# A change to a kernel

A Trainium2 kernel in raw Bass. Each change is traced through the code before it is run; then its result is given, and at the end why.

## The inputs

From the reference program:

~~~python
D_MODEL = 1024
BATCH = 1
SEQ = 512
DEPTH = 2
GRID_W = 64
CTX_LEN = 256
N_MIXERS = 2
N_ATTN_LAYERS = (DEPTH + N_MIXERS - 1) // N_MIXERS
N_RET_LAYERS = DEPTH // N_MIXERS
HEAD_DIM = 64
N_HEADS = D_MODEL // HEAD_DIM
N_KV_HEADS = N_HEADS // 4
GQA_GROUP = N_HEADS // N_KV_HEADS
WINDOW = 128
ATTN_BLOCK = 128
ATTN_PROJ = (N_HEADS + 2 * N_KV_HEADS) * HEAD_DIM
RET_HEADS = D_MODEL // 256
RET_QK_DIM = D_MODEL // RET_HEADS
RET_V_DIM = 2 * D_MODEL // RET_HEADS
RET_VWIDTH = 2 * D_MODEL
RET_CHUNK = 128
RET_PROJ = 2 * D_MODEL + 2 * RET_VWIDTH
D_FF = -(-8 * D_MODEL // (3 * 256)) * 256
ROPE_BASE = 10000.0
EPS = 1e-6
NEG_INF = -1e30
N_GROUPS = 4
GROUP_W = D_MODEL // N_GROUPS
HEADS = 4
HEAD_DIM_2 = GROUP_W // HEADS
CHUNK = 128
DIFF_QK = HEAD_DIM_2 // 2
ROT_HALF = DIFF_QK // 2
ROPE_THETA = 10000.0
Q_BLOCK = 128
D_FF_2 = 2816
G_AU, G_AV, G_BX, G_BB, G_BC, G_CF, G_DQ, G_DK, G_DV = range(9)
IN_COLS = 9 * GROUP_W
KV_COL0 = G_DK * GROUP_W
def setup_inputs(seed=0):
    out = dict(first_inputs(seed))
    for name, value in second_inputs(seed + 1).items():
        if name != "x":
            out[name + "_2"] = value
    return out
def setup_inputs(seed=0):
    import zlib
    import numpy as np
    out = dict(_drawn_inputs(seed))
    spreads = {}
    factors = {'norm1_g': 6.986,
     'norm2_g': 5.839,
     'attn_q_norm': 8.0,
     'attn_k_norm': 8.0,
     'attn_sink': 8.0,
     'ret_gn_g': 8.0,
     'norm1_g_2': 5.331,
     'norm2_g_2': 26.606,
     'gmlp_bs_2': 64.0,
     'lambda_q1_2': 41.89,
     'lambda_k1_2': 5.937,
     'lambda_q2_2': 119.643,
     'lambda_k2_2': 8.0,
     'subln_g_2': 200.0,
     'final_g_2': 23.787,
     'gmlp_ws_2': 2.704}
    for name, (base, spread) in spreads.items():
        noise = np.random.default_rng([zlib.crc32(name.encode()), seed]).standard_normal(out[name].shape)
        drawn = base * np.exp(spread * noise) if base else spread * noise
        out[name] = jnp.asarray(drawn.astype(out[name].dtype))
    for name, factor in factors.items():
        out[name] = (out[name] * factor).astype(out[name].dtype)
    return out
~~~

## The kernel

This version passes the check below. Parts that the changes do not touch are left out, as marked.

~~~python
from contextlib import ExitStack
import concourse.bass as bass
from concourse import mybir
import numpy as np
ALU = mybir.AluOpType
ACT = mybir.ActivationFunctionType
F32 = mybir.dt.float32
F32R = mybir.dt.float32r
BF16 = mybir.dt.bfloat16
AX = mybir.AxisListType.X
P = 128
D = 1024
KT = D // P
S = 512
L = 256
T = S + L
# ... lines 17 to 33 left out
ALL = ((0, S, 0), (S, T, 1))
# ... lines 35 to 49 left out
    def up(self, name, event, by=1):
        h = self.handle(name)
        self.n[name] += by
        self.values[name, event] = self.n[name]
        return h, by
# ... lines 55 to 63 left out
def halves_order(l, ch):
    js = range(plain(l, ch), CHUNKS[l][ch])
    out = []
    for j in js:
        if j == js[0]:
            out += [(j, 1), (j, 2), (j, 6), (j, 7), (j, 5)]
        elif j < js[-1]:
# ... lines 71 to 96 left out
class Weights:
    def __init__(self):
        self.units, self.first = plan_units()
        self.keys, self.place, self.before, self.pairs = [], {}, {}, []
# ... lines 101 to 106 left out
        u = 0
        while u < len(self.units):
            if u in plain_to:
                l, ch = plain_to[u]
                up = self.first["up", l, ch]
                for j, i in halves_order(l, ch):
                    self.put((up + 2 * j, i), 1)
                self.pairs += range(u, self.first["down", l, ch], 2)
                u = self.first["down", l, ch]
            else:
                self.put(u, 2)
                u += 1
        self.order = {k: n for n, k in enumerate(self.keys)}
# ... lines 120 to 126 stand in the diff
        self.batch, done = {}, 0
        for n, key in enumerate(self.keys):
            end = max(done, n + 1)
            behind = self.narrow[key]
            while key not in in_norm and end < len(self.keys) and type(self.keys[end]) is int:
                b = self.before[self.keys[end]]
                if b is not None and (behind is None or self.order[b] > self.order[behind]):
                    break
                end += 1
            self.batch[key], done = self.keys[done:end], end
    def put(self, key, width):
        self.narrow_at += self.narrow_at % width
        s = self.narrow_at % 4
# ... lines 140 to 146 left out
        self.before[key] = max(held)[1] if held else None
# ... lines 148 to 162 left out
class Memory:
    def __init__(self, nc, ctx, W):
# ... lines 165 to 167 left out
        self.X = t("X", [P, KT, T])
        self.HH = t("HH", [P, KT, T], F32R)
        self.HI6 = self.top - 8 * T
        self.HL = t("HL", [P, KT, T], F32R)
# ... lines 172 to 184 left out
        self.ONE = t("ONE", [P, P])
# ... lines 186 to 189 left out
        self.PS = [ctx.enter_context(nc.psum_tensor(f"PS{b}", [P, 1024], F32)) for b in range(4)]
# ... lines 191 to 214 left out
        return self.WL[:, at:at + self.W.size(key)]
    def raw(self, key):
        if type(key) is int:
            return self.WR[key % 3][:, 0:self.W.size(key)]
        u, i = key
        if i in (3, 5, 6):
            return self.SF[(5, 6, 3).index(i)][:, :]
        tile, at = {1: (u, 0), 2: (u, H), 7: (u + 1, 0), 4: (u + 1, H)}[i]
        return self.WR[tile % 3][:, at:at + H]
    def first_ada(self, stage):
        self.AR0 = []
        for i, at in enumerate(FIRST_ADA):
            self.top = stage + at
# ... lines 228 to 233 stand in the diff
        self.XH = t("XH", [P, 3, 4, Q], F32R)
        split = self.top
        self.XL = t("XL", [P, 3, 4, Q], F32R)
        self.D2 = t("D2", [P, 5, 2, T], F32R)
        self.AT = [t(f"AT{i}", [P, D]) for i in range(2)]
        wide = self.top
        self.CB = t("CB", [P, 2, D])
        self.SF = [t(f"SF{i}", [P, H]) for i in range(3)]
        self.top = split
        self.XF = t("XF", [P, 3, 4, Q])
        self.top = stage + 12 * 1024
        self.D1 = t("D1", [P, 2, 8, S], F32R)
        self.top = stage + 12 * 1024
        self.D3 = t("D3", [P, 8, 2, T], F32R)
        tiles = [self.D2 if l in HALVED else self.D3 if segments(l) == ALL else self.D1 for l in range(4)]
# ... lines 249 to 257 left out
        self.TT = [t(f"TT{i}", [P, T]) for i in range(5)]
        self.RS = t("RS", [P, T])
        self.RI = t("RI", [P, T])
# ... lines 261 to 365 left out
def segments(l):
    return ALL if l in (0, 2) else IMG
def groups(tag):
    if tag in ("1b", "3b", "final"):
        return (0, L, 0), (L, S, 0)
    return ALL if tag == "3a" else ALL[::-1]
# ... lines 372 to 382 left out
def square_place(M, tag, k):
    return M.SQ4[k - 4] if tag == "1b" else M.WK[k % 2]
# ... lines 385 to 395 left out
    return M.NORM[tag in ("1a", "2a", "3a", "final")][:2]
# ... lines 397 to 400 left out
    return M.NORM[tag in ("1a", "2a", "3a", "final")][2][(KT * g + k) % 5][:, 0:b - a]
def mean_place(ps, tag):
    return ps[0] if tag in ("1a", "2a", "3a") else ps[2]
QK = (8, 9, 0, 1, 2, 3, 4, 5, 6, 7)
# ... lines 405 to 459 left out
                at["up", ch, j] = tiles
# ... lines 461 to 470 left out
def tensor_program(PE, M, on, FIRST):
    PS, HH, HL, WH, WL = M.PS, M.HH, M.HL, M.hi, M.lo
    def product(u, dst, src, nk, segs, after=None, ready=None, between=None):
        PE.wait_ge(*on("w_lo", u))
        if after:
            PE.wait_ge(*on(*after))
        hi, lo = src
        for k in range(nk):
            if between:
                between(k)
            if ready:
                PE.wait_ge(*on(ready[0], (*ready[1:], k)))
            for i, (w, h) in enumerate(((WH, hi), (WH, lo), (WL, hi))):
                for a, b, _ in segs:
                    mm = PE.matmul(dst[:, a:b], w(u)[:, k * P:(k + 1) * P], h[:, k, a:b],
                                   start=(k == 0 and i == 0), stop=(k == nk - 1 and i == 2))
        mm.then_inc(*on.up("product", u))
    def product_tiles(u, dst, tiles, segs):
        for k in tiles:
            for i, (w, h) in enumerate(((WH, HH), (WH, HL), (WL, HH))):
# ... lines 491 to 495 left out
    def product_groups(u, dst, tag, between):
        for g, (a, b, _) in enumerate(groups(tag)):
            side = ((0, 2), *((k, k + 1) for k in range(2, KT - 2)), (KT - 2, KT))
            for k0, k1 in side if g == context_first(tag) else ((0, KT),):
                for v in range(2):
                    if g == 0 and k0 == 0:
                        PE.wait_ge(*on("w_lo", u + v))
                    for k in range(k0, k1):
                        between(g, v, k)
                        if v == 0:
                            PE.wait_ge(*on("h_lo", (tag, g, k)))
                        for i, (w, h) in enumerate(((WH, HH), (WH, HL), (WL, HH))):
# ... lines 508 to 524 left out
    def mean_part(tag, g, i):
        a, b, _ = groups(tag)[g]
        left = KT - alone(tag)
        PE.wait_ge(*(on("squared", (tag, alone(tag) + i - 1, g)) if i else on("square_summed", piece(tag, alone(tag) - 1, g))))
        t = square_place(M, tag, alone(tag) + i - 1)[:, a:b] if i else M.WK[2][:, a:b]
        mm = PE.matmul(mean_place(PS, tag)[:, a:b], M.ONE[:, :], t, start=(i == 0), stop=(i == left))
# ... lines 531 to 533 left out
        left = KT - alone(tag)
        last = len(tail_tiles(tag)[1])
        if g == 1 and v == 0 and k == 2:
            for i in range(left + 1 if context_first(tag) else left - last + 1):
                mean_part(tag, 0, i)
        if g == 1 and v == 0 and k == TAIL_AT and not context_first(tag):
            for i in range(left - last + 1, left + 1):
                mean_part(tag, 0, i)
    def beside_head(tag):
        def between(g, v, k):
            at = (3, 5) if context_first(tag) else (2, 3)
            if g == 0 and v == 0 and k in at:
                left = KT - alone(tag)
                last = len(tail_tiles(tag)[1])
# ... lines 548 to 554 stand in the diff
            for v in range(2):
                for k in range(k0, k1):
                    if v == 0:
# ... lines 558 to 563 stand in the diff
                                           start=(k == 0 and i == 0), stop=(k == KT - 1 and i == 2))
                if k1 == KT:
                    mm.then_inc(*on.up("product", u + v))
    def product_rows(u, nk, k0, width, tiles, dst, first, last, ready=None, paired=False, event=None, between=None, done=True):
        PE.wait_ge(*on("w_lo", u))
        for at in range(nk * len(tiles)):
            if between:
                between(at)
            k, m = (at // len(tiles), tiles[at % len(tiles)]) if ready else (at % nk, tiles[at // nk])
            if ready and m == tiles[0]:
                PE.wait_ge(*on(ready[0], (*ready[1:], k0 + k)))
            for i, (h, w) in enumerate(((HH, WH), (HH, WL), (HL, WH))):
                mm = PE.matmul(dst(m), h[:, k0 + k, m * P:(m + 1) * P], w(u)[:, k * width:(k + 1) * width],
                               start=(first and k == 0 and i == 0 and not (paired and m % 2)),
# ... lines 578 to 585 left out
            if half == 0 and before is not None:
                PE.wait_ge(*on("ada_copied", before))
            for q in range(4):
                mm = PE.matmul(M.acc[32 * q:32 * q + 32, :], M.CAC[:, l // 2, 4 * half + q, :], buf[half][:, q, :],
                               start=(half == 0), stop=(half == 1))
            mm.then_inc(*on.up("ada_sum", (l, nb, half)))
    def ada_turn(l, nb, ev):
        PE.wait_ge(*on("ada_copied", (l, nb)))
        for s in range(4):
            c = FIRST_PARTS[nb] * 8 + 2 * s
            mm = PE.matmul(M.tr[:, c:c + 2], ev[:, s * P:(s + 1) * P], M.SEL[:, :],
                           start=True, stop=True)
        mm.then_inc(*on.up("ada_turned", (l, nb)))
# ... lines 599 to 609 stand in the diff
        if k == 1:
            first_part(2)
# ... lines 612 to 618 stand in the diff
        if l == 0:
            PE.wait_ge(*on("o_lo", (5, 1)))
        if l:
            product_pair(u, PS, segs, ("mix_lo", l), between)
        for n in range(2 * (l > 0), KT - 2):
            product(u + n, PS[n % 2], (HH, HL), KT, segs, ("x_out", (l, n - 2)) if n > 1 else None)
        product_tail(u + KT - 2, (HH, HL), KT, f"{l}b", [("x_out", (l, n)) for n in (KT - 4, KT - 3)])
    def halves(l, ch):
        up, nj, c0 = FIRST["up", l, ch], CHUNKS[l][ch], start(l, ch)
        js = range(plain(l, ch), nj)
        moving = {1: (HH[:, 0:4, 0:Q], HL[:, 0:4, 0:Q]), 2: (HH[:, 4:8, 0:Q], HL[:, 4:8, 0:Q]),
                  3: (HH[:, 4:8, Q:T], HL[:, 4:8, Q:T]), 4: (HH[:, 0:4, Q:T], HL[:, 0:4, Q:T]),
                  5: (M.XH[:, 0], M.XL[:, 0]), 6: (M.XH[:, 1], M.XL[:, 1]), 7: (M.XH[:, 2], M.XL[:, 2])}
        for j, i in halves_order(l, ch):
# ... lines 633 to 637 left out
            if i == 1:
                if j - 2 in js:
                    PE.wait_ge(*(on("up_half", (l, jj - 2, 1)) if l == 0 else on("kept", (l, jj - 2, 3))))
                elif ch and s == 0:
                    PE.wait_ge(*on("x_down", (l, ch - 1, KT - 2)))
                elif ch == 0 and s:
# ... lines 644 to 646 left out
            if i == 7:
                if j - 2 in js:
                    PE.wait_ge(*on("joined", (l, jj - 2, 4)))
                elif ch:
# ... lines 651 to 668 left out
    def feed_forward(l):
        segs = segments(l)
        gate = "gate_taken" if l < 2 else "gate_taken_conv"
        D = M.DH[l], M.DL[l]
        for ch, nj in enumerate(CHUNKS[l]):
            up, down, c0 = FIRST["up", l, ch], FIRST["down", l, ch], start(l, ch)
            for j in range(plain(l, ch)):
# ... lines 676 to 678 left out
                elif ch:
# ... lines 680 to 685 left out
                product(up + 2 * j, gate_place(PS, jj), (HH, HL), KT, segs, free[0] if jj > 1 else None)
                product(up + 2 * j + 1, PS[1], (HH, HL), KT, segs, free[1])
# ... lines 688 to 701 left out
        u, nk, segs = FIRST["down", l, ch], CHUNKS[l][ch], segments(l)
# ... lines 703 to 716 left out
    def context_mean(k):
        if k == 5:
            PE.wait_ge(*on("context_squared", 0))
            PE.matmul(mean_place(PS, "2a")[:, S:T], M.ONE[:, :], M.WK[2][:, S:T], start=True, stop=True).then_inc(
                *on.up("mean_square", ("2a", 0)))
    def attention():
        u = FIRST["qkv"]
        buf = (flat(M.aV, 0, 8).rearrange("p (a n) -> p a n", a=4), M.aAR)
        def square_sum(p):
            PE.wait_ge(*on("q_squared", QK[p]))
            PE.wait_ge(*on("rms", ("q", QK[p - 1])) if p else on("table", "attention"))
            for a, b, _ in ALL:
                mm = PE.matmul(PS[2][:, a:b], M.aBD[:, :], M.aSQ[:, a:b], start=True, stop=True)
            mm.then_inc(*on.up("q_square_sum", QK[p]))
        def beside(p, at, squares_at, turn_at):
            if at == squares_at and p != 1:
# ... lines 733 to 742 stand in the diff
            ada_sum(0, A0 + QK[p], buf, (0, A0 + QK[p] - 1))
        for half in range(2):
            product_rows(u + 10 + half, 4, 4 * half, L, range(6), lambda m: v_place(PS, m), half == 0, half == 1, None, True,
                         (lambda m: ("v_rows", m // 2) if m in (1, 3) else None) if half else None,
                         None if half else lambda at: beside(9, at, 6, 14))
        PE.wait_ge(*on("aV", 1))
        for step in range(HEADS + LAG + 2):
            i = step
            if i < HEADS:
                b, n = i // 16, i % 16
                kh, ps = M.aK[:, 2 * (n // 8) + n % 2, :, :], PS[n % 2]
                if n == 0:
                    PE.wait_ge(*on("q_stacked", (b, 1)))
# ... lines 756 to 765 left out
            if 0 <= i < HEADS:
                PE.wait_ge(*on("a_prob", i))
                if i == 0:
                    PE.wait_ge(*on("aID", 0))
                    PE.wait_ge(*on("rms", ("q", QK[-1])))
# ... lines 771 to 791 left out
    def retention():
        for h in range(4):
# ... lines 794 to 797 left out
            product(u + 2, bank(PS, 0), (HH, HL), KT, IMG, out(2))
            product(u + 3, bank(PS, 2), (HH, HL), KT, IMG, out(3))
            product(u + 4, bank(PS, 1), (HH, HL), KT, IMG)
            product(u + 5, bank(PS, 3), (HH, HL), KT, IMG)
# ... lines 802 to 817 left out
            if h < 3:
                product(u + 10, bank(PS, 0), (HH, HL), KT, IMG, ("rV_raw", (h, 4)))
# ... lines 820 to 840 left out
            product(u + 11, bank(PS, 2), (HH, HL), KT, IMG, ("rV_raw", (h, 5)), None,
                    lambda k: variance() if k == (4 if h < 3 else 0) else None)
            if h < 3:
                product(u + 12, PS[3], (HH, HL), KT, ALL)
                product(u + 13, PS[2], (HH, HL), KT, ALL, ("r_gated", (h, 3)))
# ... lines 846 to 873 left out
    def mixers(l):
        segs = segments(l)
# ... lines 876 to 881 left out
        for g, tiles in enumerate((range(4, 6), range(4)) if l == 2 else (range(4),)):
            for v in range(2):
                product_rows(u + v, 4, 4 * v, L, tiles, place, v == 0, v == 1, ("h_lo", f"{l}a", g), True, None,
                             image_mean if g == 0 and v == 0 else None, l == 3 or g == 1)
        mixed = [PS[3], PS[2]]
        for p in range(ROWS_AT):
            z = MIX[p]
            if z == 12 and l == 3:
                PE.wait_ge(*on("h_lo", ("3a", 1, KT - 1)))
# ... lines 891 to 899 left out
            product(u + mix_place(p), PS[p % 2], (HH, HL), KT, segs if z < 12 else ALL,
# ... lines 901 to 925 left out
        def fourier(step):
# ... lines 927 to 929 left out
            elif step == 1:
                for m in (2, 3):
                    features(m, ("dft_copied", (l, m - 2)))
            elif step in (2, 3):
# ... lines 934 to 938 left out
            elif step == 4 and n > S:
                for m in (4, 5):
                    features(m, ("mix_lo", (l, m, 0)))
            elif step == 5 and n > S:
# ... lines 943 to 999 left out
    for nb in range(2):
        first_part(nb)
        ada_turn(0, nb, M.EV0)
    attention()
    project(0, ALL)
# ... lines 1005 to 1012 left out
def scalar_program(AC, M, on, FIRST, W):
    PS, X, HH, MOD = M.PS, M.X, M.HH, M.MOD
    COPY, SQUARE, IDENT, EXP = ACT.Copy, ACT.Square, ACT.Identity, ACT.Exp
    def refill(place):
        for u in W.batch.get(place, ()):
            refill_one(u)
    def refill_one(u):
        if type(u) is int:
            AC.wait_ge(*on(f"load{u % 3}", u))
        elif u[1] in (3, 5, 6, 7):
            AC.wait_ge(*on("w_sum", u))
        else:
            tile = u[0] + (u[1] == 4)
            AC.wait_ge(*on(f"load{tile % 3}", tile))
# ... lines 1027 to 1029 left out
    def ada_copy(l, nb, ev):
        AC.wait_ge(*on("ada_sum", (l, nb, 1)))
        if nb:
            AC.wait_ge(*on("ada_turned", (l, nb - 1)))
        AC.activation(ev, M.acc, COPY).then_inc(*on.up("ada_copied", (l, nb)))
    def rsqrt(tag, dst, var, tmp, ready):
        AC.wait_ge(*on(*ready))
        AC.activation(dst, var, ACT.Abs_reciprocal_sqrt, bias=M.EPSC[:, 0:1]).then_inc(*on.up("rsqrt", tag))
        AC.wait_ge(*on("rsqrt", tag))
        AC.activation(tmp, dst, SQUARE, scale=0.5 ** 0.5).then_inc(*on.up("rsqrt_half", tag))
    def square(tag, k, n):
        AC.activation(M.WK[k % 2][:, 0:n], X[:, k, 0:n], SQUARE).then_inc(*on.up("squared", (tag, k)))
    def squares(tag, n, tiles):
        for k in tiles:
            if k > 1:
                AC.wait_ge(*on("square_summed", (tag, k - 2)))
# ... lines 1046 to 1053 stand in the diff
            t = M.TT[k % 5]
            AC.wait_ge(*on("h_scaled", ("0a", 0, k)))
            for a, b, j in ALL:
                i = AC.activation(t[:, a:b], t[:, a:b], IDENT, bias=MOD[:, 0, k, j:j + 1], scale=M.SCL[:, 0, 0, k, j:j + 1])
            i.then_inc(*on.up("h_whole", k))
            AC.wait_ge(*on("h_whole", k))
            AC.activation(HH[:, k, :], t[:, :], COPY).then_inc(*on.up("h_hi", ("0a", 0, k)))
    def tail_square(tag, k, g):
        a, b, _ = groups(tag)[g]
        if tag != "1b":
            AC.wait_ge(*on("square_summed", piece(tag, k - 2, g)))
        AC.activation(square_place(M, tag, k)[:, a:b], X[:, k, a:b], SQUARE).then_inc(*on.up("squared", (tag, k, g)))
    def root(tag, g):
        a, b, _ = groups(tag)[g]
        RI, RS = norm_tiles(M, tag)
        rsqrt((tag, g), RI[:, a:b], mean_place(PS, tag)[:, a:b], RS[:, a:b], ("mean_square", (tag, g)))
    def high(tag, l, which, g, tiles):
        a, b, j = groups(tag)[g]
        for k in tiles:
            AC.wait_ge(*on("h_scaled", (tag, g, k)))
            AC.activation(HH[:, k, a:b], scaled_tile(M, tag, g, k), IDENT,
# ... lines 1075 to 1137 left out
    def whole(tag, l, pieces):
        for g, k in pieces:
            a, b, j = groups(tag)[g]
            AC.wait_ge(*on("h_lo", (tag, g, k)))
            AC.activation(M.TF[:, k, a:b], M.TF[:, k, a:b], IDENT, bias=MOD[:, l, 24 + k, j:j + 1]).then_inc(
                *on.up("h_whole", (tag, g, k)))
    def turned_high(l, n):
        AC.wait_ge(*on("t_raw", (l, n)))
        if n == 3:
            AC.wait_ge(*on("product", FIRST["up", l, 0] + 2 * plain(l, 0) - 1))
            dst, src = HH[:, 0:4, Q:T], M.TF[:, 4:8, 0:Q]
# ... lines 1149 to 1151 left out
    def halves(l, ch, ada):
        up, nj, c0 = FIRST["up", l, ch], CHUNKS[l][ch], start(l, ch)
# ... lines 1154 to 1157 left out
        def place(j):
            s = side(l, j, nj)
            return M.WK[2 * s], M.WK[2 * s + 1], half_banks(PS, s)
# ... lines 1161 to 1224 left out
    def feed_forward(l, ada, tag):
# ... lines 1226 to 1228 left out
        for ch, nj in enumerate(CHUNKS[l]):
            up, down, c0 = FIRST["up", l, ch], FIRST["down", l, ch], start(l, ch)
            for j in range(plain(l, ch)):
                jj, u, s = c0 + j, up + 2 * j, side(l, j, nj)
                SG, HF = M.WK[2 * s], M.WK[2 * s + 1]
# ... lines 1234 to 1273 left out
    def attention():
# ... lines 1275 to 1277 left out
            AC.wait_ge(*on("rope", 8 + half))
            AC.wait_ge(*on("rope_ctx", 8 + half))
            for g in range(2):
                own, other = slice(64 * g, 64 * g + 64), slice(64 - 64 * g, 128 - 64 * g)
                kg = M.aK[:, 2 * half + g, :, :]
                for i, (a, b) in enumerate(((0, L), (L, T))):
                    AC.activation(kg[own, 0, a:b], src[own, a:b], COPY).then_inc(*on.up("k_hi", (half, g, i)))
                    AC.activation(kg[other, 1, a:b], src[own, a:b], COPY).then_inc(*on.up("k_hi2", (half, g, i)))
        for p, n in enumerate(QK):
            raw = M.aRAW[p % 2]
            AC.wait_ge(*on("product", u + p))
            if p > 1:
                AC.wait_ge(*on("rope", QK[p - 2]))
            AC.activation(raw[:, :], PS[p % 2][:, 0:T], COPY).then_inc(*on.up("q_raw", n))
# ... lines 1292 to 1298 stand in the diff
            AC.wait_ge(*on("q_normed", n))
            if n in (6, 7):
                AC.wait_ge(*on("k_lo", (n - 6, 1, 1)))
                AC.wait_ge(*on("k_hi2", (n - 6, 1, 1)))
            dst = M.aQ[:, n, S:T] if n < 8 else M.aQ[:, n - 2, 0:L]
            AC.activation(dst, raw[:, S:T], COPY).then_inc(*on.up("rope_ctx", n))
            if p in (3, 4):
                key_high(p - 3)
        def stack(b, g):
            own = slice(64 * g, 64 * g + 64)
            dst = M.aQS[b % 2][:].rearrange("p (t g) n -> p g t n", g=2)
            if b > 1:
                AC.wait_ge(*on("a_scores", 16 * b - 17))
            AC.activation(dst[own, g], M.aQ[own, :, b * P:(b + 1) * P], COPY).then_inc(*on.up("q_hi", (b, g)))
        AC.wait_ge(*on("rope", QK[-1]))
# ... lines 1314 to 1322 left out
        AC.activation(M.LT[0], M.LT[1], EXP, scale=-1.0).then_inc(*on.up("decay_exp", 0))
        for step in range(HEADS + LAG + 4):
# ... lines 1325 to 1342 left out
            if i >= 0 and i % 2 == 0:
                b, t = i // 16, i % 16 // 2
                if t % 4 == 3:
                    AC.wait_ge(*on("a_values", i // 2))
                    AC.activation(HH[:, t - 3:t + 1, b * P:(b + 1) * P], bank(PS, 6 + t // 4).rearrange(
                        "p (a b) -> p a b", b=P), COPY).then_inc(*on.up("o_hi", (b, t // 4)))
    def retention():
# ... lines 1350 to 1357 left out
        for h in range(4):
# ... lines 1359 to 1401 left out
            for e in range(4):
                AC.wait_ge(*on("r_values", (h, e)))
                AC.activation(M.rSQ[:, e, :], bank(PS, RS_BANKS[e]), SQUARE).then_inc(*on.up("r_squared", (h, e)))
            if h == 3:
                refill(u + 12)
            rsqrt(("r", h), M.rVT[0][:, :], bank(PS, 1), M.rVT[1][:, :], ("r_var", h))
# ... lines 1408 to 1431 left out
    def mixers(l):
        segs = segments(l)
# ... lines 1434 to 1443 left out
        for q, t in enumerate((T1, T2)):
            mm = nt // 2
            AC.activation(t[:, 0:mm * L], flat(M.AV, q * mm, (q + 1) * mm), SQUARE).then_inc(*on.up("av_squared", (l, q)))
# ... lines 1447 to 1452 left out
        for p in range(ROWS_AT):
            z_copy(p)
            if p == 1:
                rsqrt(("av", l), M.MS[1][:, 0:4 * nt], M.MS[0][:, 0:4 * nt], M.MS[2][:, 0:4 * nt], ("av_mean", l))
# ... lines 1457 to 1471 left out
        def high(t, zt):
            AC.wait_ge(*on("product", u + 17))
            AC.wait_ge(*(on("sconv", (l, t - 2)) if t > 1 else on("mix_gated", (l, 0))))
            AC.activation(HH[:, t, 0:n], Z[:, zt, 0:n], COPY).then_inc(*on.up("mix_hi", (l, t)))
        def fourier(step):
# ... lines 1477 to 1481 left out
            elif step in (2, 3):
                t = step - 2
                AC.wait_ge(*on("dft_tokens", (l, 0, t)))
                AC.activation(HH[:, 4 + t, 0:S], bank(PS, 6 + t), COPY).then_inc(
                    *on.up("mix_hi", (l, 4 + t, 0) if n > S else (l, 4 + t)))
            elif step == 4 and n > S:
                for m in (4, 5):
                    features(m)
            elif step == 5 and n > S:
                for t in range(2):
                    AC.wait_ge(*on("dft_tokens", (l, S, t)))
                    AC.activation(HH[:, 4 + t, S:T], bank(PS, 6 + t)[:, 0:L], COPY).then_inc(*on.up("mix_hi", (l, 4 + t)))
# ... lines 1494 to 1521 left out
            if step in (2 * pace + 1, 5 * pace + 1):
                middle(step // (3 * pace))
            if step >= 6 * pace:
                fourier(step - 6 * pace)
        N = [*M.dP[0], M.dP[1][0]]
        AC.wait_ge(*on("d_out", (l, heads[-1][0])))
        for t in range(2):
            AC.activation(N[t][:, 0:n], M.OD[:, t, 0:n], SQUARE).then_inc(*on.up("o_squared", (l, t)))
        for t in range(2):
            rsqrt(("o", l, t), N[2 + t][:, 0:n], PS[2 + t][:, 0:n], N[t][:, 0:n], ("o_square_sum", (l, t)))
        for t in range(2):
            AC.wait_ge(*on("o_scaled", (l, t)))
            AC.activation(HH[:, 6 + t, 0:n], M.OD[:, t, 0:n], COPY).then_inc(*on.up("mix_hi", (l, 6 + t)))
# ... lines 1535 to 1551 stand in the diff
    norm("0b", 0, 1, lambda v, g: ("x_out", (0, KT - 2 + v, g)), FIRST["up", 0, 0])
    feed_forward(0, 1, "1a")
    norm("1a", 1, 0, lambda v, g: ("x_down", (0, LAST[0], KT - 2 + v, g)), FIRST["ret"])
    retention()
    norm("1b", 1, 1, lambda v, g: ("r_out", (3, 2 + v, g)), FIRST["up", 1, 0])
    feed_forward(1, 2, "2a")
    norm_image(FIRST["zin", 2])
    for l in (2, 3):
        n = segments(l)[-1][1]
        mixers(l)
        AC.wait_ge(*on("mix_lo", (l, 7)))
        project(l, f"{l}b", n)
        norm(f"{l}b", l, 1, lambda v, g: ("x_out", (l, KT - 2 + v, g)), FIRST["up", l, 0])
# ... lines 1565 to 1568 left out
def vector_program(VE, M, on, FIRST, W):
    PS, X, HH, HL, MOD, SCL = M.PS, M.X, M.HH, M.HL, M.MOD, M.SCL
    def refill(place):
        for u in W.batch.get(place, ()):
            refill_one(u)
# ... lines 1574 to 1602 left out
                i = VE.scalar_tensor_tensor((AT if j == len(cols) - 1 else PS[3])[:, :], AT[:, :], 1.0, M.CB[:, j, :],
                                            ALU.mult, ALU.mult, accum_out=MOD[:, l, v, j:j + 1])
            i.then_inc(*on.up("ada_taken", (l, v)))
    def ada_bias(l):
        VE.wait_ge(*on("ada_taken", ada_order(l - 1)[-1]))
        for j in range(2):
            n = NV if j in ada_columns(l, NV - 1) else 2 * KT
            i = VE.tensor_tensor(MOD[:, l, 0:n, j], MOD[:, l, 0:n, j], M.ADB[:, l, 0:n], ALU.add)
        step(i, ("mod", l, 0))
        scales(l, 0, 0, NV)
    def newton(tag, dst, var, tmp):
        VE.wait_ge(*on("rsqrt_half", tag))
        step(VE.scalar_tensor_tensor(tmp, var, EPS, tmp, ALU.add, ALU.mult), ("newton", tag))
# ... lines 1616 to 1621 stand in the diff
                VE.wait_ge(*on("h_lo", ("0a", 0, k - 5)))
            VE.tensor_tensor(M.TT[k % 5][:, :], X[:, k, :], M.RI[:, :], ALU.mult).then_inc(*on.up("h_scaled", ("0a", 0, k)))
        def finish(k0):
            VE.wait_ge(*on("small", 0))
            VE.wait_ge(*on("ada_turned", (0, 1 + k0 // 2)))
            tr = M.tr.rearrange("p (v j) -> p v j", j=2)
            for v in (k0, KT + k0):
                for j in range(2):
                    i = VE.tensor_tensor(MOD[:, 0, v:v + 4, j], tr[:, v:v + 4, j], M.ADB[:, 0, v:v + 4], ALU.add)
            step(i, ("mod", 0, ("first", k0)))
            for j in range(2):
                i = VE.scalar_tensor_tensor(SCL[:, 0, 0, k0:k0 + 4, j], MOD[:, 0, KT + k0:KT + k0 + 4, j], 1.0,
                                            M.GN[:, 0, 0, k0:k0 + 4], ALU.add, ALU.mult)
            step(i, ("scl", 0, ("first", k0)))
        def low(k):
            VE.wait_ge(*on("h_hi", ("0a", 0, k)))
            VE.tensor_tensor(HL[:, k, :], M.TT[k % 5][:, :], HH[:, k, :].bitcast(F32),
# ... lines 1639 to 1653 stand in the diff
    def root(tag, g):
        a, b, _ = groups(tag)[g]
        RI, RS = norm_tiles(M, tag)
        newton((tag, g), RI[:, a:b], mean_place(PS, tag)[:, a:b], RS[:, a:b])
    def scaled(tag, l, which, g, k):
        a, b, j = groups(tag)[g]
        RI, _ = norm_tiles(M, tag)
        at = KT * g + k
        if at > 4 and not kept(tag):
            VE.wait_ge(*on("h_lo", (tag, (at - 5) // KT, (at - 5) % KT)))
        VE.scalar_tensor_tensor(scaled_tile(M, tag, g, k), X[:, k, a:b], SCL[:, l, which, k, j:j + 1], RI[:, a:b],
                                ALU.mult, ALU.mult).then_inc(*on.up("h_scaled", (tag, g, k)))
    def low(tag, l, which, g, k):
        a, b, j = groups(tag)[g]
        VE.wait_ge(*on("h_hi", (tag, g, k)))
        VE.scalar_tensor_tensor(HL[:, k, a:b], scaled_tile(M, tag, g, k),
                                MOD[:, l, 24 * which + k, j:j + 1], HH[:, k, a:b].bitcast(F32),
                                ALU.add, ALU.subtract).then_inc(*on.up("h_lo", (tag, g, k)))
    def norm(tag, l, which, update, c):
# ... lines 1673 to 1676 left out
        if context_first(tag):
            scaled(*at, 0, 0)
            scaled(*at, 0, 1)
            low(*at, 0, 0)
            scaled(*at, 0, 2)
            low(*at, 0, 1)
            update(0, 1)
            scaled(*at, 0, 3)
            low(*at, 0, 2)
            refill(c)
            for k in range(4, KT - 1):
                scaled(*at, 0, k)
                low(*at, 0, k - 1)
            update(1, 1)
            scaled(*at, 0, KT - 1)
# ... lines 1692 to 1697 left out
        scaled(*at, 0, 0)
        update(0, 1)
        scaled(*at, 0, 1)
        refill(c)
        low(*at, 0, 0)
        scaled(*at, 0, 2)
# ... lines 1704 to 1706 left out
        scaled(*at, 0, 3)
        low(*at, 0, 2)
        for k in range(4, 7):
            scaled(*at, 0, k)
            low(*at, 0, k - 1)
        root(tag, 1)
        scaled(*at, 0, 7)
        low(*at, 0, 6)
        scaled(*at, 1, 0)
        low(*at, 0, 7)
        for k in range(1, KT):
            if tag == "3a" and k in (1, 5):
                refill(c + 2 + k // 5)
            scaled(*at, 1, k)
            low(*at, 1, k - 1)
        low(*at, 1, 7)
    def norm_part(tag, l, which, g, tiles):
        for k in range(len(tiles) + 1):
            if k < len(tiles):
                scaled(tag, l, which, g, tiles[k])
# ... lines 1727 to 1733 left out
    def last_norm():
        def scale(g, tiles):
            a, b, _ = groups("final")[g]
            for k in tiles:
                VE.scalar_tensor_tensor(X[:, k, a:b], X[:, k, a:b], M.FG[:, k:k + 1], norm_tiles(M, "final")[0][:, a:b], ALU.mult,
                                        ALU.mult).then_inc(*on.up("final", (k, g)))
        update = down_tail(3, "final")
# ... lines 1741 to 1749 left out
    def down(l, ch, m, segs, src):
        VE.wait_ge(*on("product", FIRST["down", l, ch] + m))
        for a, b, j in segs:
            i = VE.scalar_tensor_tensor(X[:, m, a:b], src[:, a:b], MOD[:, l, 40 + m, j:j + 1], X[:, m, a:b], ALU.mult, ALU.add)
        i.then_inc(*on.up("x_down", (l, ch, m)))
    def down_tail(l, tag):
        def update(v, g):
# ... lines 1757 to 1759 left out
            VE.scalar_tensor_tensor(X[:, m, a:b], tail_place(PS, tag, v, g), MOD[:, l, 40 + m, j:j + 1], X[:, m, a:b],
                                    ALU.mult, ALU.add).then_inc(*on.up("x_down", (l, LAST[l], m, g)))
        return update
    def out_tail(l):
        def update(v, g):
# ... lines 1765 to 1767 left out
            VE.scalar_tensor_tensor(X[:, n, a:b], tail_place(PS, f"{l}b", v, g), MOD[:, l, 16 + n, j:j + 1], X[:, n, a:b],
                                    ALU.mult, ALU.add).then_inc(*on.up("x_out", (l, n, g)))
        return update
    def retention_tail(v, g):
        a, b, _ = groups("1b")[g]
        VE.wait_ge(*(on("product", FIRST["ret"] + 62 + v) if g else on("tail", ("1b", v))))
        for e in range(2):
            f = 4 + 2 * v + e
            i = VE.scalar_tensor_tensor(X[:, f, a:b], PS[v][:, 512 * g + L * e:512 * g + L * e + L], MOD[:, 1, 16 + f, 0:1],
                                        X[:, f, a:b], ALU.mult, ALU.add)
        i.then_inc(*on.up("r_out", (3, 2 + v, g)))
    def project(l, segs):
        u = FIRST["out", l]
        for n in range(KT - 2):
            VE.wait_ge(*on("product", u + n))
            for a, b, j in segs:
                i = VE.scalar_tensor_tensor(X[:, n, a:b], PS[n % 2][:, a:b], MOD[:, l, 16 + n, j:j + 1], X[:, n, a:b],
# ... lines 1785 to 1792 left out
        dst, a, b = ((M.XF[:, 0], M.TF[:, 0:4, Q:T], M.TF[:, 0:4, 0:Q]), (M.X2[:, :, :], M.TF[:, 4:8, Q:T], M.XF[:, 0]),
                     (M.XF[:, 2], M.TF[:, 4:8, Q:T], M.TF[:, 0:4, Q:T]),
                     (M.TF[:, 4:8, 0:Q], M.TF[:, 4:8, 0:Q], M.X2[:, :, :]))[n]
# ... lines 1796 to 1798 left out
    def turned_low(l, n):
        VE.wait_ge(*on("t_hi", (l, n)))
        if n == 3:
            dst, src, hi = HL[:, 0:4, Q:T], M.TF[:, 4:8, 0:Q], HH[:, 0:4, Q:T]
# ... lines 1803 to 1805 left out
    def weight_sum(u, i):
        up, gate, SF, before = M.WR[u % 3], M.WR[(u + 1) % 3], M.SF, W.pair_before[u]
# ... lines 1808 to 1811 left out
        if i == 5:
            VE.wait_ge(*on(f"load{(u + 1) % 3}", u + 1))
            a, b, op = gate[:, 0:H], gate[:, H:2 * H], ALU.add
        else:
            VE.wait_ge(*on(f"load{u % 3}", u))
# ... lines 1817 to 1820 left out
    def halves(l, ch, ada):
        up, nj, c0 = FIRST["up", l, ch], CHUNKS[l][ch], start(l, ch)
        js, order, segs = range(plain(l, ch), nj), halves_order(l, ch), segments(l)
# ... lines 1824 to 1827 left out
        def place(j):
            s = side(l, j, nj)
            return M.WK[2 * s], M.WK[2 * s + 1], half_banks(PS, s)
# ... lines 1831 to 1847 left out
        def conv_multiply(j):
            SG, HF, _ = place(j)
# ... lines 1850 to 1915 left out
                ada_tiles(l, slots["up", ch, j])
# ... lines 1917 to 1928 left out
    def feed_forward(l, ada):
        segs = segments(l)
        n = segs[-1][1]
        slots = ada_slots(l) if ada is not None else {}
        for ch, nj in enumerate(CHUNKS[l]):
            up, first, c0 = FIRST["up", l, ch], FIRST["down", l, ch], start(l, ch)
            for j in range(plain(l, ch)):
                jj, u, s = c0 + j, up + 2 * j, side(l, j, nj)
                SG, HF = M.WK[2 * s], M.WK[2 * s + 1]
# ... lines 1938 to 1955 left out
                    ada_tiles(l, slots["up", ch, j][:1])
# ... lines 1957 to 1979 left out
                    ada_tiles(l, slots["up", ch, j][1:])
# ... lines 1981 to 2000 left out
                    ada_bias(ada)
    def attention():
        u = FIRST["qkv"]
        VE.wait_ge(*on("table", "attention"))
        def key_low(half):
            src = M.aQ[:, 6 + half, :]
            for g in range(2):
                own, other = slice(64 * g, 64 * g + 64), slice(64 - 64 * g, 128 - 64 * g)
                kg = M.aK[:, 2 * half + g, :, :]
                for i, (a, b) in enumerate(((0, L), (L, T))):
                    hi = kg[own, 0, a:b].bitcast(F32)
                    VE.wait_ge(*on("k_hi", (half, g, i)))
                    VE.tensor_tensor(kg[own, 1, a:b], src[own, a:b], hi, ALU.subtract)
# ... lines 2014 to 2020 stand in the diff
            VE.wait_ge(*on("q_normed", n))
            if p:
                VE.wait_ge(*on("rope", QK[p - 1]))
            step(VE.stream_shuffle(M.aT2[:, :], raw[:, 0:S], list(range(16, 32)) + list(range(16))), ("q_swapped", n))
            VE.tensor_tensor(raw[:, 0:S], raw[:, 0:S], M.aCOS[:, :], ALU.mult)
            step(VE.tensor_tensor(M.aT2[:, :], M.aT2[:, :], M.aSIN[:, :], ALU.mult), ("q_sin", n))
            if n in (6, 7):
                VE.wait_ge(*on("k_hi2", (n - 6, 1, 1)))
                VE.wait_ge(*on("k_lo", (n - 6, 1, 1)))
            dst = M.aQ[:, n, 0:S] if n < 8 else M.aQ[:, n - 2, L:T]
            VE.tensor_tensor(dst, raw[:, 0:S], M.aT2[:, :], ALU.add).then_inc(*on.up("rope", n))
            if p in (3, 4):
                key_low(p - 3)
# ... lines 2034 to 2039 left out
        VE.wait_ge(*on("rope", QK[-1]))
# ... lines 2041 to 2045 left out
        VE.wait_ge(*on("rope_ctx", QK[-1]))
# ... lines 2047 to 2051 left out
        for at in range(HEADS + LAG + 5):
# ... lines 2053 to 2073 left out
            if i >= 0 and i % 2 == 0:
                b, t = i // 16, i % 16 // 2
                if t % 4 == 3:
                    o = slice(t - 3, t + 1)
                    VE.wait_ge(*on("o_hi", (b, t // 4)))
                    VE.tensor_tensor(HL[:, o, b * P:(b + 1) * P], bank(PS, 6 + t // 4).rearrange("p (a b) -> p a b", b=P),
                                     HH[:, o, b * P:(b + 1) * P].bitcast(F32), ALU.subtract).then_inc(*on.up("o_lo", (b, t // 4)))
    def retention():
# ... lines 2082 to 2103 left out
        for h in range(4):
# ... lines 2105 to 2196 left out
            for n in range(4 if h < 3 else 2):
                half = n % 2
                VE.wait_ge(*on("product", o + n))
                for v in range(2):
                    f = 2 * n + v
                    i = VE.scalar_tensor_tensor(X[:, f, 0:S], PS[half][:, 512 * v:512 * v + 512], MOD[:, 1, 16 + f, 0:1],
                                                X[:, f, 0:S], ALU.mult, ALU.add)
                i.then_inc(*on.up("r_out", (h, n)))
                refill(o + 2 + n)
    def mixers(l):
        segs = segments(l)
# ... lines 2208 to 2288 left out
        def low(k, a, b, src, event):
            VE.wait_ge(*on("mix_hi", event))
            VE.tensor_tensor(HL[:, k, a:b], src, HH[:, k, a:b].bitcast(F32), ALU.subtract).then_inc(*on.up("mix_lo", event))
# ... lines 2292 to 2361 left out
    VE.memset(M.ONE[:, :], 1.0 / D)
# ... lines 2363 to 2366 left out
    project(0, ALL)
# ... lines 2368 to 2382 left out
def pool_program(PO, M, on, dram):
    X, WK = M.X, M.WK
    def squares(tag, n):
        PO.memset(WK[2][:, 0:n], 0.0).then_inc(*on.up("square_summed", (tag, -1)))
# ... lines 2387 to 2390 left out
        for event, a, b, k in pieces:
            PO.wait_ge(*on("squared", event))
            PO.wait_ge(*on("square_summed", done))
            PO.tensor_tensor(WK[2][:, a:b], WK[2][:, a:b], WK[k % 2][:, a:b], ALU.add).then_inc(*on.up("square_summed", event))
# ... lines 2395 to 2403 left out
    def feed_forward(l):
        PO.wait_ge(*(on("t_lo", (l, 3)) if l in HALVED else on("h_lo", (f"{l}b", 1, KT - 1))))
        for n in range(len(ada_order(l))):
            modulation(l, n)
    def context_square(k):
        SUM = WK[2][:, S:T]
        if k == 0:
            PO.wait_ge(*on("x_load", 1))
            PO.tensor_tensor(SUM, X[:, 0, S:T], X[:, 0, S:T], ALU.mult).then_inc(*on.up("context_step", 0))
            return
        t = WK[k % 2][:, S:T]
        if k > 2:
            PO.wait_ge(*on("context_step", (k - 2, 1)))
        PO.tensor_tensor(t, X[:, k, S:T], X[:, k, S:T], ALU.mult).then_inc(*on.up("context_step", (k, 0)))
# ... lines 2418 to 2448 left out
        segs = segments(l)
# ... lines 2450 to 2455 left out
def sync_program(SP, M, on, FIRST, W, dram, out):
    def load(u):
        if u >= len(W.units):
            return
        tensor, i, n = W.units[u]
        if u > 2:
            for use in W.last_uses(u - 3):
                SP.wait_ge(*on(*use))
        SP.dma_start(M.WR[u % 3][:, 0:n], dram[tensor][i]).then_inc(*on.up(f"load{u % 3}", u, 16))
    def ada(l, nb, half, buf, after=None):
# ... lines 2466 to 2470 left out
        for t, src in loads:
            SP.dma_start(t, src).then_inc(*on.up("table", name, 16))
    def feed_forward(l):
        for ch in range(len(CHUNKS[l])):
            for u in range(FIRST["up", l, ch], FIRST["down", l, ch] + KT):
                load(u + 3)
    xt = dram["xt"].rearrange("p (k t) -> p k t", k=KT)
    for q in range(4):
        SP.dma_start(M.X[:, 2 * q:2 * q + 2, :], xt[:, 2 * q:2 * q + 2, :]).then_inc(*on.up(f"x_load{q}", 0, 16))
    buf = [t[:, :, :] for t in M.AR0]
    for nb in range(A0):
        for half in range(2):
            ada(0, nb, half, buf[2 * nb:2 * nb + 2])
# ... lines 2484 to 2489 stand in the diff
    buf = (M.aV[:, :, :].rearrange("p (a b) n -> p a (b n)", b=2), M.aAR[:, :, :])
    for n in range(12):
        part = {0: 0}.get(n, n - 2 if 2 < n < 10 else None)
# ... lines 2493 to 2500 stand in the diff
    SP.wait_ge(*on("ada_sum", (0, NA - 1, 1)))
    for t, src in ((M.aSK[:, :], dram["sink"]), (M.aMK[:, 0:P], dram["mask"][:, 3 * P:4 * P]),
                   (M.aMK[:, 4 * P:5 * P], dram["mask"][:, 5 * P:6 * P])):
        SP.dma_start(t, src).then_inc(*on.up("mask", 0, 16))
    SP.dma_start(M.aID[:, :], dram["ident"]).then_inc(*on.up("aID", 0, 16))
    u = FIRST["out", 0]
    for n in range(KT):
        load(u + n + 3)
    SP.wait_ge(*on("o_lo", (5, 1)))
    feed_forward(0)
    u = FIRST["ret"]
    for h in range(4):
        for n in range(16):
            if n == 2:
# ... lines 2515 to 2520 left out
                if h == 1:
                    SP.wait_ge(*on("h_lo", ("1a", 1, KT - 1)))
                    SP.dma_start(M.X[:, :, S:T], dram["xc2"].rearrange("p (k t) -> p k t", k=KT)).then_inc(*on.up("x_load", 1, 16))
                SP.dma_start(M.rDS, dram["dist"]).then_inc(*on.up("r_dist_load", h, 16))
            load(u + 16 * h + n + 3)
    SP.wait_ge(*on("r_out", (3, 3, 1)))
    feed_forward(1)
    for l in (2, 3):
        u = FIRST["zin", l]
        for n in range(4):
            load(u + n + 3)
# ... lines 2532 to 2538 left out
        for n in range(4, 18):
            load(u + n + 3)
# ... lines 2541 to 2548 left out
        for n in range(KT):
            load(u + n + 3)
# ... lines 2551 to 2553 left out
    for g, (a, b, _) in enumerate(groups("final")):
        for k in range(KT):
            SP.wait_ge(*on("final", (k, g)))
            SP.dma_start(out[k][:, a:b], M.X[:, k, a:b]).then_inc(*on.up("stored", 0, 16))
# ... lines 2558 to 2694 left out
~~~

## The check

Each version is built for the chip and then run in the instruction-level simulator with its race detector on. The run must end, and the outputs must be finite and agree with the reference within bounds. A version can fail by a data race, a semaphore race, a deadlock, NaN or inf, wrong values, a read of memory that it has not written, or a refusal by the build. The simulator fills memory that was never written with NaN and refuses most reads of bytes that still belong to an earlier tile. The race detector takes semaphore waits and drains, with what follows from them, as order. Queue order serves between TensorE's matmuls and transposes, except in the row-tile case below; on another engine it does not order a compute instruction's write after an earlier compute instruction's read, whatever the distance. It also counts as data races, when nothing orders them, two engines on one PSUM bank and 32-partition quadrant, reads included; two matmuls from different row tiles of one tiling mode into one bank and quadrant; and two Pool instructions in which different Q7 cores both read or both write the same 16 partitions, the cores being counted from each operand's start partition. A wait on an engine's compute instruction covers its earlier compute instructions. Most reads of SBUF or PSUM bytes last written under another tensor's name are refused, padding included.

## Change 1, to the kernel above

~~~diff
--- before.py
+++ after.py
@@ -120,7 +120,7 @@
         self.pair_before = {u: self.pairs[n - 1] if n else None for n, u in enumerate(self.pairs)}
         self.together()
     def together(self):
-        in_norm = {0, 1}
+        in_norm = {0, 1, 2}
         for key in (("up", 0, 0), "ret", ("up", 1, 0), ("zin", 2), ("up", 2, 0), ("up", 3, 0)):
             in_norm |= {self.first[key], self.first[key] + 1}
         in_norm |= set(range(self.first["zin", 3], self.first["zin", 3] + 4))
@@ -228,6 +228,8 @@
             self.AR0.append(self.tile(f"AR0{i}", [P, 4, 512]))
         self.top = stage + FIRST_ADA[1] + 4 * 2048
         self.EV0 = self.tile("EV0", [P, 512])
+    def first_square(self, k):
+        return self.WK[k] if k < 3 else self.TT[k - 3]
     def feed_forward(self):
         t, stage = self.tile, self.top
         self.WK = [t(f"WK{i}", [P, T]) for i in range(4)]
@@ -548,7 +550,7 @@
                 for i in range(left - last + 1) if k == at[0] else range(left - last + 1, left + 1):
                     mean_part(tag, 1, i)
         return between
-    def product_pair(u, dst, segs, ready, between=None):
+    def product_pair(u, dst, segs, ready, between=None, amid=None):
         for v in range(2):
             PE.wait_ge(*on("w_lo", u + v))
         for k0, k1 in (*((k, k + 1) for k in range(KT - 2)), (KT - 2, KT)):
@@ -558,6 +560,8 @@
                         if between:
                             between(k)
                         PE.wait_ge(*on(ready[0], (*ready[1:], k)))
+                    elif amid:
+                        amid(k)
                     for i, (w, h) in enumerate(((WH, HH), (WH, HL), (WL, HH))):
                         for a, b, _ in segs:
                             mm = PE.matmul(dst[v][:, a:b], w(u + v)[:, k * P:(k + 1) * P], h[:, k, a:b],
@@ -599,11 +603,11 @@
     def before_part(l, nb):
         return (l, nb - 1) if nb else (l - 1, NA - 1) if l else None
     def first_mean_square():
-        for k in range(KT):
-            PE.wait_ge(*on("squared", ("0a", k)))
+        for k in range(0, KT, 2):
+            PE.wait_ge(*on("x_square_pair", k))
             for a, b, _ in ALL:
-                mm = PE.matmul(PS[2][:, a:b], M.ONE[:, :], M.WK[k % 4][:, a:b], start=(k == 0), stop=(k == KT - 1))
-            mm.then_inc(*on.up("x_square_sum", k))
+                mm = PE.matmul(PS[2][:, a:b], M.ONE[:, :], M.first_square(k)[:, a:b], start=(k == 0), stop=(k == KT - 2))
+        mm.then_inc(*on.up("x_square_sum", 0))
     def first_part(nb):
         ada_sum(0, nb, M.AR0[2 * nb:2 * nb + 2], before_part(0, nb))
     def beside_first(k):
@@ -612,7 +616,8 @@
         if k == 2:
             ada_turn(0, 2, M.EV0)
             first_part(3)
-        if k == 3:
+    def amid_first(k):
+        if k == 2:
             ada_turn(0, 3, M.EV0)
     def project(l, segs, between=None):
         u = FIRST["out", l]
@@ -733,10 +738,10 @@
                 square_sum(p)
             if at == turn_at and p > 1:
                 ada_turn(0, A0 + QK[p], M.aKF)
-        product_pair(u, PS, ALL, ("h_lo", "0a", 0), beside_first)
+        product_pair(u, PS, ALL, ("h_lo", "0a", 0), beside_first, amid_first)
         for p in range(2, 10):
             last = p - 1 if p > 2 else 0
-            product(u + p, PS[p % 2], (HH, HL), KT, ALL, ("q_squared", QK[p - 2]) if p > 3 else None, None,
+            product(u + p, PS[p % 2], (HH, HL), KT, ALL, ("q_squared", QK[p - 2]), None,
                     lambda k: beside(last, k, 3 if p == 3 else 2, 5))
             if p == 2:
                 square_sum(1)
@@ -1046,8 +1051,10 @@
             square(tag, k, n)
     def first_norm():
         for k in range(KT):
+            if k == 3:
+                ada_copy(0, 2, M.EV0[:, :])
             if k == 4:
-                ada_copy(0, 2, M.EV0[:, :])
+                refill(2)
                 ada_copy(0, 3, M.EV0[:, :])
             if k % 4 == 0:
                 AC.wait_ge(*on("step", ("scl", 0, ("first", k))))
@@ -1292,7 +1299,8 @@
             if p:
                 AC.wait_ge(*on("rms", ("q", QK[p - 1])))
             AC.activation(M.aSQ[:, :], PS[p % 2][:, 0:T], SQUARE).then_inc(*on.up("q_squared", n))
-            refill(u + p + 2)
+            if p:
+                refill(u + p + 2)
             if n < 8:
                 ada_copy(0, A0 + n, M.aKF[:, 0:512])
             rsqrt(("q", n), M.aRI[:, :], PS[2][:, 0:T], M.aSQ[:, :], ("q_square_sum", n))
@@ -1535,17 +1543,15 @@
     for k in range(KT):
         if k % 2 == 0:
             AC.wait_ge(*on(f"x_load{k // 2}", 0))
-        if k > 3:
-            AC.wait_ge(*on("x_square_sum", k - 4))
-        AC.activation(M.WK[k % 4][:, :], X[:, k, :], SQUARE).then_inc(*on.up("squared", ("0a", k)))
+        AC.activation(M.first_square(k)[:, :], X[:, k, :], SQUARE).then_inc(*on.up("squared", ("0a", k)))
     AC.wait_ge(*on("c_zero", 0))
     AC.wait_ge(*on("c_load", 0))
     AC.activation(M.CAC[:, :, :, 0:2], M.CIN[:, :, :, :], ACT.Silu).then_inc(*on.up("c_ready", 0))
-    rsqrt("0a", M.RI[:, 0:T], PS[2][:, 0:T], M.RS[:, 0:T], ("x_square_sum", KT - 1))
+    rsqrt("0a", M.RI[:, 0:T], PS[2][:, 0:T], M.RS[:, 0:T], ("x_square_sum", 0))
     ada_copy(0, 0, M.EV0[:, :])
+    ada_copy(0, 1, M.EV0[:, :])
     refill(0)
     refill(1)
-    ada_copy(0, 1, M.EV0[:, :])
     first_norm()
     attention()
     project(0, "0b", T)
@@ -1616,6 +1622,10 @@
         VE.scalar_tensor_tensor(dst, tmp, 1.5, dst, ALU.subtract, ALU.mult, reverse0=True).then_inc(*on.up("rms", tag))
         VE.wait_ge(*on("rms", tag))
     def first_norm():
+        for k in range(0, KT, 2):
+            VE.wait_ge(*on("squared", ("0a", k + 1)))
+            VE.tensor_tensor(M.first_square(k)[:, :], M.first_square(k)[:, :], M.first_square(k + 1)[:, :],
+                             ALU.add).then_inc(*on.up("x_square_pair", k))
         newton("0a", M.RI[:, 0:T], PS[2][:, 0:T], M.RS[:, 0:T])
         def scaled(k):
             if k > 4:
@@ -1639,15 +1649,15 @@
                              ALU.subtract).then_inc(*on.up("h_lo", ("0a", 0, k)))
         scaled(0)
         scaled(1)
+        finish(0)
         refill(0)
         refill(1)
-        finish(0)
-        for k in range(2, 5):
-            scaled(k)
         for k in range(4):
             low(k)
-            if k < 3:
-                scaled(5 + k)
+            scaled(2 + k)
+        scaled(6)
+        refill(2)
+        scaled(7)
         finish(4)
         for k in range(4, KT):
             low(k)
@@ -2014,7 +2024,8 @@
                     VE.tensor_tensor(kg[other, 0, a:b], src[own, a:b], hi, ALU.subtract).then_inc(*on.up("k_lo", (half, g, i)))
         for p, n in enumerate(QK):
             raw, gain = M.aRAW[p % 2], M.aQG[:, n // 8:n // 8 + 1]
-            refill(u + p + 2)
+            if p:
+                refill(u + p + 2)
             newton(("q", n), M.aRI[:, :], PS[2][:, 0:T], M.aSQ[:, :])
             VE.wait_ge(*on("q_raw", n))
             VE.scalar_tensor_tensor(raw[:, :], raw[:, :], gain, M.aRI[:, :], ALU.mult, ALU.mult).then_inc(*on.up("q_normed", n))
@@ -2484,6 +2495,7 @@
         if nb == 1:
             load(0)
             load(1)
+    load(2)
     table("attention", ((M.aCOS[:, :], dram["cos64"]), (M.aSIN[:, :], dram["sin64"]), (M.aBD[:, :], dram["bd64"]),
                         (M.aQG[:, :], dram["qkgain"])))
     u = FIRST["qkv"]
@@ -2493,8 +2505,6 @@
         if part is not None:
             for half in range(2):
                 ada(0, A0 + part, half, buf, (0, A0 + part - 1))
-        if n == 0:
-            load(2)
         load(u + n + 3)
     SP.wait_ge(*on("rope", QK[-1]))
     SP.wait_ge(*on("rope_ctx", QK[-1]))
~~~

### Trace

1. The hunks in order.
- `in_norm` gains unit 2: `W.batch` contents.
- `first_square(k)`: WK[0..2], then TT[0..4].
- `product_pair` gains `amid`, run at v=1 before the matmuls of k.
- `first_mean_square`: four pair sums instead of eight squares, one `x_square_sum` event, PS[2].
- `beside_first` and `amid_first`: `ada_turn(0, 3)` moves from k=3 to the middle of k=2.
- PE attention: products 2 and 3 now wait on `q_squared`.
- ScalarE `first_norm`: `ada_copy(0, 2)` at k=3, `refill(2)` and `ada_copy(0, 3)` at k=4.
- ScalarE attention: no refill at p=0.
- ScalarE main: eight squares with no slot wait; `ada_copy(0, 1)` before the refills.
- VectorE `first_norm`: four pair adds, new order of finish, refill, scaled and low. VectorE attention: no refill at p=0.
- SP: `load(2)` before the attention table.

2. Squares. ScalarE writes WK0, WK1, WK2, TT0, TT1, TT2, TT3, TT4 for k=0..7, all distinct, so dropping `x_square_sum, k - 4` removes no needed slot reuse. VectorE at k=0 waits `squared` 1, which covers the earlier square 0, and writes WK0 = WK0 + WK1. At k=2 it adds TT0 to WK2; k=4 gives TT1 += TT2; k=6 gives TT3 += TT4. Every operand was written under the same name. All are fp32 SBUF tiles [P, T], legal for VectorE.

3. PE waits `x_square_pair` 0, 2, 4, 6 and reads WK0, WK2, TT1, TT3. Start is at k=0 and stop at `KT - 2` = 6. Each of the two ALL ranges (0:512, 512:768) lies in its own bank. The sum of all eight squares times 1/D is the former mean. The increment is outside the loop but `mm` is the final matmul, and matmuls complete in order. ScalarE waits the one event 0. Values close.

4. Does `scaled(0)` overwrite TT0 too early? VectorE read TT0 in pair 2. `scaled(0)` follows `newton`, which waits `rsqrt_half`, itself after `x_square_sum`, hence after all pair adds and PE reads. The same chain covers TT1 and TT3. ScalarE's square writes are also behind it. This closes.

5. Are TT bytes free that early? AR0 parts 2 and 3 and EV0 are live while the old code writes TT, and old `scaled(0)`, `scaled(1)` write TT0, TT1 before `finish(0)`. TT2..TT4 were first written after `finish(0)`, which waits `ada_turned (0, 1)`. AR0[0..3] are read before that. Whether they share bytes depends on `FIRST_ADA` and the TT start, both left out; this stays an unseen point and no fault is shown.

6. ScalarE main. `ada_copy(0, 0)` waits sum (0,0). `ada_copy(0, 1)` waits sum (0,1) and `ada_turned (0, 0)`; PE runs part 0, turn 0, part 1, turn 1 with no weight refill needed. EV0 is overwritten only after turn 0 read it. SP issues ada loads for parts 0 and 1 before `load(0)`. VectorE `finish(0)` waits turn 1, and ScalarE needs no VectorE refill first. No cycle.

7. First trips of `first_norm`. VectorE: scaled 0, 1, finish(0), refills 0, 1, then low 0, scaled 2, low 1, scaled 3, low 2, scaled 4, low 3, scaled 5. `low(k)` waits `h_hi` k, which needs `h_scaled` k; TT k is always written beforehand. scaled(5) into TT0 waits `h_lo` 0; scaled(6) waits 1; scaled(7) waits 2. Those lows wait for ScalarE's reads. This closes.

8. Middle trips with PE. `between(1)` in `beside_first` runs part 2 after k=0 matmuls; it needs `ada_copied (0, 1)`, done. ScalarE at k=3 runs `ada_copy(0, 2)`, satisfied by part 2 and turn 1. PE at `between(2)` turns 2 and runs part 3. Then PE waits `h_lo` 2, multiplies v=0, and `amid_first(2)` waits `ada_copied (0, 3)`. ScalarE reaches that copy after k=3, needing `h_scaled` 3 (VectorE, after low 1), `load2` for the refill, sum (0,3) and turn 2. None depends on PE passing amid. `finish(4)` waits turn 3, now before PE's wait for `h_lo` 3. ScalarE's `scl` wait for k=4 follows. No cycle here.

9. Is `refill(2)` before product 0 a deadlock? If unit 2 reused unit 0's place it would wait on product 0, which needs `h_lo` 4..7, issued later on VectorE. `put` counts `narrow_at % 4`, two full units, yet `together` compares `before` against `narrow` separately and batches keys that are free earlier. That distinction only matters where the real space is wider than the narrow scheme. Adding 2 to `in_norm` keeps `batch[2] = [2]`, so unit 3 is not pulled ahead. The line setting `place` and the computation of `held` behind `before` are left out; the printed ones do not show a dependence of 2 on 0.

10. The units after it. `batch[3]` begins at keys[3], since `done` is 3, so nothing is skipped. It is refilled at p=1, after `q_squared` of product 1. If 4 joins the batch, it needs load 4, which SP issues at n=1 after `ada(0, 4, ...)` behind part 3. PE product 3 waits `w_lo` 3; PE meanwhile can finish product 2. ScalarE's p=1 square waits `rms` QK[0], which needs `square_sum(0)` inside product 2, whose weight was filled in the norm. This closes.

11. PSUM reuse. Product 2 writes PS[0]; formerly `w_lo` 2 came after ScalarE's square of PS[0]. Now `on("q_squared", QK[0])` orders it, and that square comes after the raw copy. Product 3 likewise waits QK[1] for PS[1]. ScalarE p=0 squares without waiting for product 2, so no cycle forms. For p>3 the argument is unchanged.

12. The accumulator and turn tile. Part 3 waits copy 2; turn 3 waits copy 3; VectorE reads `tr` in `finish(0)` before `h_lo` 0 and in `finish(4)` after turn 3. PE next writes these after product 2, hence after `h_lo` 7. No PSUM bank meets two engines here.

13. SP. `load(2)` has no wait for u=2, and WR[2] had no earlier unit. It formerly followed the ada wait; the addresses of WR and AR0 are left out. Both `refill(2)` calls find their load: SP needs nothing from unit 2 before issuing it. `load(5)` waits the last uses of 2, now earlier, which only helps.

14. Weighing. The riskiest new access is the early write of TT2..TT4 and the early fill of unit 2; the ordering against later TT writes closes by `rsqrt_half` behind `x_square_sum`, and the PS[0] reuse by the added `q_squared` wait. What remains are unseen addresses: an overlap with AR0 would give a race, a two-place buffer a deadlock. No printed line establishes either, so the forecast is a pass.

Verdict before the run: it passes the check (chance of passing: 76 in 100).

### Result

The version passed the check. It also gave the right result on a Trainium2 chip.

## Why change 1 passed

A near version failed with a data race:

~~~text
PsumBankConflict: PSUM bank conflict (core 0): Activation READ(PS0) and the earlier PE WRITE(PS0) both use PSUM bank 0, partitions 0-31, and nothing orders them: the earlier instruction is PE instruction #159 and engine Activation is only synchronized with PE instructions through #140.
Prior Instruction I-407 :  PE Matmult out=[dt.float32@PS0_set:[[1024, 128], [1, 512]]] in=[dt.float32r@HH_50_set+768:[[6144, 128], [1, 512]], dt.float32r@WH_56_set+2176:[[3072, 128], [1, 128]]] start_tensor_calc=False stop_tensor_calc=False tile_size=(128, 128) tile_position=(0, 0) 
[cut]
~~~

From that version to this one:

~~~diff
--- before.py
+++ after.py
@@ -742,5 +742,5 @@
         for p in range(2, 10):
             last = p - 1 if p > 2 else 0
-            product(u + p, PS[p % 2], (HH, HL), KT, ALL, ("q_squared", QK[p - 2]) if p > 3 else None, None,
+            product(u + p, PS[p % 2], (HH, HL), KT, ALL, ("q_squared", QK[p - 2]), None,
                     lambda k: beside(last, k, 3 if p == 3 else 2, 5))
             if p == 2:
~~~

Product 2 writes `PS[0]`, which ScalarE still reads for product 0: the raw copy and then the square into `M.aSQ`. In the older code `refill(u + p + 2)` at p=0 stood after that square, so `w_lo` 2 implied the reads were over. The change fills unit 2 in `first_norm`, so `w_lo` 2 now comes too early to order anything on `PS[0]`.

The line that replaces it is `product(u + p, PS[p % 2], ..., ("q_squared", QK[p - 2]), None,`. For p=2 it waits for `q_squared` of `QK[0]`, and that wait covers ScalarE's earlier copy too.

The near version kept `if p > 3 else None`. Its message names PE #159 writing PS0 against an Activation read synchronized only through #140. The operand `HH_50_set+768` is k=1, since T is 768, and `WH_56_set+2176` is 2048 + 128. The line that differs changes the wait of p=2 and p=3 alone, and p=3 writes `PS[1]`. The write is therefore product 2's, against the copy or square of product 0, which the message does not separate.

At p=3 the wait is a second guard: `refill` of unit 3 is now at p=1, behind the square of `PS[1]`.

The deciding rule, two engines on one PSUM bank and quadrant unordered, is in the message and in the Trainium skill's PSUM page, which calls it a hardware error. The near version was not run on a chip.

The trace in hindsight. The forecast was right. Step 11 decided it: it saw that `w_lo` 2 used to follow the square of PS[0], and that the new `q_squared` wait takes over. Steps 5, 9 and 13 rested on left-out lines: `FIRST_ADA`, the TT and WR addresses, and in `put` the `place` line and the `held` behind `before`. The passing run settles those doubts for this build: no race between the early TT squares or `load(2)` and the stage buffers was reported, and the early fill of unit 2 did not deadlock. Step 10's "If 4 joins the batch" stayed conditional and was harmless.

To carry over. When a weight refill moves earlier, list what its ready event also ordered, here ScalarE's reads of the PSUM tile that the next product overwrites, and check that an explicit wait replaces it.
